# A change to a kernel

A Trainium2 kernel in raw Bass. Each change is traced through the code before it is run; then its result is given, and at the end why.

## The inputs

From the reference program:

~~~python
D_MODEL = 1024
BATCH = 1
SEQ = 1024
DEPTH = 2
DEC_BATCH = 8
DEC_SEQ = 4
PAST_LEN = 512
PAGE_SIZE = 128
N_MIXERS = 2
N_A_LAYERS = (DEPTH + 1) // 2
N_B_LAYERS = DEPTH // 2
N_HEADS = 8
HEAD_DIM = D_MODEL // N_HEADS
N_KV_HEADS = 2
GROUP = N_HEADS // N_KV_HEADS
IDX_HEADS = 8
IDX_DIM = 64
TOPK_MAX = 256
Q_BLOCK = 128
POOL_WINDOWS = (2, 4, 8, 16)
N_POOL_GROUPS = len(POOL_WINDOWS)
POOL_GROUP_DIM = D_MODEL // N_POOL_GROUPS
POOL_STATE = max(POOL_WINDOWS) - 1
D_FF = 4 * D_MODEL
RMS_EPS = 1e-6
Q_W = N_HEADS * HEAD_DIM
KV_W = N_KV_HEADS * HEAD_DIM
QI_W = IDX_HEADS * IDX_DIM
PROJ_SPLITS = (Q_W, Q_W + KV_W, Q_W + 2 * KV_W, Q_W + 2 * KV_W + QI_W, Q_W + 2 * KV_W + QI_W + IDX_DIM)
D_PROJ = Q_W + 2 * KV_W + QI_W + IDX_DIM + IDX_HEADS
kernel_name = 'dsa_pool_hybrid_step'
_drawn_inputs = setup_inputs
def setup_inputs(seed: int = 0) -> dict:
    key = jax.random.key(seed)
    ks = jax.random.split(key, 24)
    f32 = jnp.float32
    n_pages = PAST_LEN // PAGE_SIZE
    n_used = DEC_BATCH * n_pages
    n_pool = n_used + n_used // 4
    def nrm(k, shape, s):
        return jax.random.normal(k, shape, f32) * s
    page_table = jax.random.permutation(ks[6], n_pool)[:n_used].reshape(DEC_BATCH, n_pages).astype(jnp.int32)
    return {
        'x_prompt': nrm(ks[0], (BATCH, SEQ, D_MODEL), 1.0),
        'x_sample': nrm(ks[1], (DEC_BATCH, DEC_SEQ, D_MODEL), 1.0),
        'cache_k': nrm(ks[2], (N_A_LAYERS, n_pool, PAGE_SIZE, N_KV_HEADS, HEAD_DIM), 1.0),
        'cache_v': nrm(ks[3], (N_A_LAYERS, n_pool, PAGE_SIZE, N_KV_HEADS, HEAD_DIM), 1.0),
        'cache_kidx': nrm(ks[4], (N_A_LAYERS, n_pool, PAGE_SIZE, IDX_DIM), 1.0),
        'state_pool': nrm(ks[5], (N_B_LAYERS, DEC_BATCH, POOL_STATE, D_MODEL), 1.0),
        'page_table': page_table,
        'c_prompt': nrm(ks[7], (BATCH, D_MODEL), 1.0),
        'c_sample': nrm(ks[8], (DEC_BATCH, D_MODEL), 1.0),
        'norm_mix_g': 1.0 + nrm(ks[9], (DEPTH, D_MODEL), 0.05),
        'norm_ffn_g': 1.0 + nrm(ks[10], (DEPTH, D_MODEL), 0.05),
        'w_mod': nrm(ks[11], (DEPTH, D_MODEL, 6 * D_MODEL), 0.5 * D_MODEL ** -0.5),
        'b_mod': nrm(ks[12], (DEPTH, 6 * D_MODEL), 0.02),
        'dsa_w_in': nrm(ks[13], (N_A_LAYERS, D_MODEL, D_PROJ), D_MODEL ** -0.5),
        'dsa_w_o': nrm(ks[14], (N_A_LAYERS, N_HEADS * HEAD_DIM, D_MODEL), (N_HEADS * HEAD_DIM) ** -0.5),
        'pool_w': nrm(ks[15], (N_B_LAYERS, N_POOL_GROUPS, POOL_GROUP_DIM, POOL_GROUP_DIM), POOL_GROUP_DIM ** -0.5),
        'pool_scale': 1.0 + nrm(ks[16], (N_B_LAYERS, D_MODEL), 0.1),
        'w_up': nrm(ks[17], (DEPTH, D_MODEL, D_FF), D_MODEL ** -0.5),
        'w_down': nrm(ks[18], (DEPTH, D_FF, D_MODEL), D_FF ** -0.5),
        'final_norm_g': 1.0 + nrm(ks[19], (D_MODEL,), 0.05),
    }
def setup_inputs(seed=0):
    import zlib
    import numpy as np
    out = dict(_drawn_inputs(seed))
    spreads = {}
    factors = {}
    for name, (base, spread) in spreads.items():
        noise = np.random.default_rng([zlib.crc32(name.encode()), seed]).standard_normal(out[name].shape)
        drawn = base * np.exp(spread * noise) if base else spread * noise
        out[name] = __import__('jax').numpy.asarray(drawn.astype(out[name].dtype))
    for name, factor in factors.items():
        out[name] = (out[name] * factor).astype(out[name].dtype)
    return out
~~~

## The kernel

This version passes the check below. Parts that the changes do not touch are left out, as marked.

~~~python
from contextlib import ExitStack
import numpy as np
import concourse.bass as bass
from concourse import mybir
ALU = mybir.AluOpType
ACT = mybir.ActivationFunctionType
F32 = mybir.dt.float32
F32R = mybir.dt.float32r
I32 = mybir.dt.int32
D = 1024
SEQ = 1024
NB = 8
DT = 4
# ... lines 14 to 16 left out
HEADS = 8
HD = 128
KV = 2
GROUP = HEADS // KV
IH = 8
# ... lines 22 to 28 stand in the diff
KT8 = D // P
NS = NB * DT
ROWS = SEQ + NS
NC = 3
CW = ROWS // NC
LASTP = SEQ - 2 * CW
TILES = SEQ // P
NVEC = 6 * KT8
UNIT = KT8 * P
# ... lines 38 to 40 left out
SC_IDX = ID ** -0.5
# ... lines 42 to 47 left out
LATE, EARLY = slice(0, 4), slice(4, 7)
LATE_V, LATE_A, EARLY_A, EARLY_V = [0, 1], [2, 3], [4, 5], 6
SIGNED = slice(2, 6)
S_COL = COL_OF[None]
BITS = 31
# ... lines 53 to 59 stand in the diff
U_MLP1 = U_POOL + 2
G_IN = 0
G_O = G_IN + 3 * N_IN
# ... lines 63 to 91 left out
def hybrid_step(nc, x_prompt, x_sample, cache_k, cache_v, cache_kidx, state_pool, page_table, c_prompt, c_sample,
# ... lines 93 to 95 left out
    with ctx:
# ... lines 97 to 100 left out
        def sb(name, shape, dt=F32):
            offset = top[0]
            top[0] = (offset + 4 * int(np.prod(shape[1:])) + 31) // 32 * 32
            return at(name, shape, dt, offset)
# ... lines 105 to 120 left out
        wiq = sb("wiq", [P, TILES, IH])
        x = sb("x", [P, KT8, ROWS])
        wraw = sb("wraw", [P, 2, UNIT])
        whi = sb("whi", [P, 2, UNIT], F32R)
        wlo = sb("wlo", [P, 2, UNIT], F32R)
        r1 = top[0]
        hhi = sb("hhi", [P, KT8, ROWS], F32R)
        hlo = sb("hlo", [P, KT8, ROWS], F32R)
        s1 = top[0]
        qt = sb("qt", [P, HEADS, ROWS])
        kt = sb("kt", [P, KV, ROWS])
        vr = sb("vr", [P, TILES + 1, KW])
# ... lines 133 to 139 stand in the diff
        xrow = put("xrow", [P, 4, D])
        sqx = put("sqx", [P, 2, KT8, P])
        vrow = put("vrow", [P, 2, P])
        crow = put("crow", [9, D])
# ... lines 144 to 149 left out
        hf = put("hf", [P, KT8, ROWS])
# ... lines 151 to 221 left out
        def bank(i):
            return pair[i // 2][:, i % 2, :]
# ... lines 224 to 233 left out
        def sem(name):
            return ctx.enter_context(nc.semaphore(name))
# ... lines 236 to 238 left out
        raw_in = [sem(f"raw_in{i}") for i in range(2)]
# ... lines 240 to 243 left out
        hi_ready, lo_ready = sem("hi_ready"), sem("lo_ready")
        up_ready, up_empty = sem("up_ready"), sem("up_empty")
        down_ready, down_empty = sem("down_ready"), sem("down_empty")
        square_done, hid_square, hid_ready = sem("square_done"), sem("hid_square"), sem("hid_ready")
        sqx_ready, acc_done = sem("sqx_ready"), sem("acc_done")
        acc_first, sq_ready, sq_used = sem("acc_first"), sem("sq_ready"), sem("sq_used")
# ... lines 250 to 257 stand in the diff
        kir_in = [sem(f"kir_in{i}") for i in range(2)]
        ki_upper, ki_rest, q_upper, q_rest = (sem(n) for n in ("ki_upper", "ki_rest", "q_upper", "q_rest"))
# ... lines 260 to 278 left out
        ext_ready, pooled_done, pooled_hi = sem("ext_ready"), sem("pooled_done"), sem("pooled_hi")
        srow_in, srow_t, srow_done = sem("srow_in"), sem("srow_t"), sem("srow_done")
# ... lines 281 to 287 stand in the diff
            return counts[key]
        def chain(eng, ins, key, signal):
# ... lines 290 to 292 left out
        def load_pages(sp, dst, cache, signal, b):
            for n in range(PAGES):
                sp.dma_start(dst[:, n, :], cache[0, bass.ds(page(sp, b, n), 1)].rearrange(
# ... lines 296 to 323 left out
        def mod_bias(dve, n, src):
            layer, m = MOD_LIST[n]
            dve.wait_ge(mod_t, n + 1)
            dve.tensor_tensor(mod[:, layer, 2 * m:2 * m + 2, :], src[:, 0:18].rearrange("p (a b) -> p a b", a=2),
                              bmod[:, NVEC * layer + 2 * m:NVEC * layer + 2 * m + 2].unsqueeze(2)
                              .to_broadcast([P, 2, 9]), ALU.add).then_inc(mod_done, 1)
        def finish_mod(dve, layer, halves):
# ... lines 331 to 336 left out
            if layer == 1:
                a = mod[:, 1, 16:24, :]
# ... lines 339 to 351 stand in the diff
            act.wait_ge(raw_in[slot], landed)
            if free is not None:
                act.wait_ge(*free)
            act.activation(whi[:, slot, :], wraw[:, slot, :], ACT.Copy).then_inc(hi_ready, 1)
        def split_unit_lo(pool, u, slot):
            pool.wait_ge(hi_ready, u + 1)
            pool.tensor_tensor(wlo[:, slot, :], wraw[:, slot, :], whi[:, slot, :], ALU.subtract).then_inc(lo_ready, 1)
        FIRST = [(0, 0), (1, 0), (0, 1), (1, 1), (0, 2), (1, 2)]
        def norm_rows(pe, sn):
            def ready(c, k):
                pe.wait_ge(lo_done, 24 * sn + 8 * c + k + 1)
                if c == 2 and k == 0:
                    pe.wait_ge(hs_done, sn + 1)
            return ready
        def products(pe, out, slot, w, cols, ks, hi, lo, c, ready=None):
            wh = whi[:, slot, :].rearrange("p (k c) -> p k c", c=w)
            wl = wlo[:, slot, :].rearrange("p (k c) -> p k c", c=w)
            r = slice(c * CW, (c + 1) * CW)
            for n, (kw, kr) in enumerate(ks):
                if ready is not None:
                    ready(c, kr)
                a, b = wh[:, kw, cols], wl[:, kw, cols]
                pe.matmul(out, a, hi[:, kr, r], start=(n == 0), stop=False)
                pe.matmul(out, a, lo[:, kr, r], start=False, stop=False)
                last = pe.matmul(out, b, hi[:, kr, r], start=False, stop=(n == len(ks) - 1))
            return last
        def residual(dve, g, c, d, layer, gate):
            dve.wait_ge(down_ready, g + 1)
            dve.wait_ge(down_empty, g)
# ... lines 381 to 392 left out
            ins.then_inc(down_empty, 1)
            return False
        def residual_end(dve, gate_count, d):
            dve.wait_ge(gated, gate_count)
            xs = x[:, d, SEQ:ROWS]
            dve.tensor_tensor(xs, xs, small[:, 32:64], ALU.add).then_inc(down_empty, 1)
        acc_rows = acc[:, :, :].rearrange("p c w -> p (c w)")
        split_norms = {0: 0, 1: 1, 3: 2}
        T_BASE = (0, 25, 74)
        def square(act, n, d, c):
            src = x[:, d, c * CW:(c + 1) * CW]
            if d == 0:
                act.activation(acc[:, c, :], src, ACT.Square).then_inc(acc_first, 1)
# ... lines 406 to 409 left out
            act.activation(sq[:, i % 4, :], src, ACT.Square).then_inc(sq_ready, 1)
# ... lines 411 to 420 left out
        def norm_tensor(pe, n):
            for t, r in enumerate(ROW0):
                if n:
                    pe.wait_ge(sq_used, 21 * n - 2 + (r + P - 1) // CW)
# ... lines 425 to 442 left out
        def norm_spread(pe, n):
            for t in range(TILES + 1):
                pe.wait_ge(diag_ready, (TILES + 1) * n + t + 1)
                out = wide(3)[:, t * P:(t + 1) * P] if t < TILES else bank(5)[:, 0:NS]
                src = diag[:, t, :] if t < TILES else diag[:, t, P - NS:P]
                pe.matmul(out, cst[:, C_1:C_1 + P], src, start=True, stop=True).then_inc(root_mm, 1)
# ... lines 449 to 451 left out
        def sample_scaled(dve, n, layer, shift, dst):
# ... lines 453 to 455 left out
            for t in range(DT):
                src = four(ts[:])[:, :, :, t]
# ... lines 458 to 475 left out
        def split_rows_scalar(act, n, layer, shift):
            tb = T_BASE[split_norms[n]]
            for i in range(24):
                if i == 16:
                    act.wait_ge(t_ready, tb + 17)
                    act.activation(hhi[:, :, SEQ:ROWS], ts[:], ACT.Copy).then_inc(hh_ready, 1)
# ... lines 482 to 510 left out
        with nc.Block() as block:
            @block.sync
            def _(sp):
# ... lines 514 to 520 left out
                def load_x(i):
                    if i >= 4:
                        sp.wait_ge(xt_ready, i - 3)
                    src = x_prompt[0, i * P:(i + 1) * P, :] if i < TILES else x_sample.rearrange("b t d -> (b t) d")
                    sp.dma_start(xrow[0:src.shape[0], i % 4, :], src).then_inc(xrow_in[i % 4], 16)
# ... lines 526 to 529 left out
                for i, src in enumerate((norm_mix_g, norm_ffn_g)):
                    sp.dma_start(vrow[16 * i:16 * i + 16, 0, :],
                                 src.rearrange("l (a b) -> (l a) b", b=P)).then_inc(vrow_in, 16)
# ... lines 533 to 537 left out
                    load_mod(i)
                for i in range(4, TILES + 1):
                    load_x(i)
# ... lines 541 to 548 stand in the diff
                pe.wait_ge(crow_in, 32)
                for k in range(KT8):
# ... lines 551 to 584 left out
            def _(act):
                act.wait_ge(crow_t, 1)
                act.activation(cexp[:], bank(6)[:, 0:72], ACT.Exp, scale=-1.0).then_inc(cexp_done, 1)
                for i in range(TILES + 1):
                    act.wait_ge(xt_ready, i + 1)
                    n = P if i < TILES else NS
                    act.activation(x[:, :, i * P:i * P + n],
                                   wide(i % 2).rearrange("p (k c) -> p k c", k=KT8)[:, :, 0:n],
                                   ACT.Copy).then_inc(xt_done, 1)
# ... lines 594 to 626 left out
                dve.wait_ge(mod_done, NH)
                finish_mod(dve, 0, (0,))
# ... lines 629 to 642 stand in the diff
                sp.wait_ge(out_st, 16)
                sp.wait_ge(vs_st, 16)
            @block.scalar
            def _(act):
# ... lines 647 to 649 left out
                def rows_of_v(s):
                    act.wait_ge(vt_t, s + 1)
                    g, i = divmod(s, 2)
                    if s < 4:
                        act.activation(vr[:, 4 * i:4 * i + 4, g * P:(g + 1) * P],
                                       bank(6 + s % 2).rearrange("p (i c) -> p i c", i=4), ACT.Copy).then_inc(vr_done, 1)
                    else:
                        g = s - 4
                        act.activation(vr[0:NS, TILES, g * P:(g + 1) * P], bank(6 + s % 2)[0:NS, 0:P],
                                       ACT.Copy).then_inc(vr_done, 1)
# ... lines 660 to 675 left out
            def _(pe):
                def rows_of_v(s):
                    pe.wait_ge(down_empty, 6)
                    if s >= 2:
                        pe.wait_ge(vr_done, s - 1)
                    g, i = divmod(s, 2)
                    if s < 4:
                        for a in range(4):
                            t = 4 * i + a
                            ins = pe.transpose(bank(6 + s % 2)[:, a * P:(a + 1) * P], vt[:, g, t * P:(t + 1) * P], ident)
                    else:
                        ins = pe.transpose(bank(6 + s % 2)[0:NS, 0:P], vt[:, s - 4, SEQ:ROWS], ident)
                    ins.then_inc(vt_t, 1)
                norm_spread(pe, 0)
                pe.wait_ge(hi_ready, 2)
                pe.wait_ge(lo_ready, 2)
                for u, c in FIRST:
                    products(pe, bank(3 * (1 - u) + c)[:, 0:CW], u, P, slice(0, P), [(k, k) for k in range(KT8)],
                             hhi, hlo, c, ready=norm_rows(pe, 0)).then_inc(down_ready, 1)
# ... lines 695 to 701 stand in the diff
                        products(pe, bank(3 + c)[0:m, 0:CW], u % 2, P, slice(0, m),
                                 [(k, k) for k in range(KT8)], hhi, hlo, c).then_inc(down_ready, 1)
# ... lines 704 to 706 left out
            def _(dve):
                split_rows_vector(dve, 0, 0, 0)
                for p, (u, c) in enumerate(FIRST):
                    dve.wait_ge(down_ready, p + 1)
# ... lines 711 to 723 stand in the diff
            if n % 8 == 0 and 1 <= n // 8 <= NB + 1:
                index_steps.append(("sample", n // 8 - 1))
# ... lines 726 to 730 left out
        with nc.Block() as block:
            @block.sync
            def _(sp):
                sp.dma_start(ptb[:], page_table.rearrange("b (o n) -> o (b n)", o=1)).then_inc(pt_in, 16)
                sp.dma_start(qit[:], qi[ID:2 * ID, :, SEQ:ROWS]).then_inc(qit_in, 16)
# ... lines 736 to 743 left out
                for i in range(TILES + 1):
# ... lines 745 to 750 left out
                    sp.dma_start(ko, krow[0:n, i % 4, 0:KW]).then_inc(krow_st[i % 4], 16)
                    sp.dma_start(io, krow[0:n, i % 4, KW:KW + ID]).then_inc(krow_st[i % 4], 16)
# ... lines 753 to 768 left out
            def _(pool):
                for j in range(len(IDX_TILES)):
                    s = j % 2
                    pool.wait_ge(q_rest, 2 * j + 2)
                    pool.dma_start(qa[ID:P, s], moved[0:ID, s]).then_inc(q_moved[s], 16)
                    pool.dma_start(qb[0:ID, s], moved[ID:P, s]).then_inc(q_moved[s], 16)
            @block.tensor
            def _(pe):
                for i in range(TILES + 1):
# ... lines 778 to 784 left out
                    pe.transpose(o[0:n, KW + ID:KW + ID + IH], wi[0:IH, i * P:i * P + n],
                                 ident_of(IH)).then_inc(krow_t, 1)
# ... lines 787 to 846 left out
            def _(act):
                def upper(j):
# ... lines 849 to 853 left out
                    act.activation(qa[0:ID, s], qi[0:ID, :, r], ACT.Copy).then_inc(q_upper, 1)
                    act.activation(moved[ID:P, s], qi[ID:P, :, r], ACT.Copy).then_inc(q_upper, 1)
                act.activation(ki_hi[:], ki2[:, 0:SEQ], ACT.Copy).then_inc(ki_upper, 1)
                upper(0)
                upper(1)
                for i in range(TILES + 1):
# ... lines 860 to 864 left out
                    act.activation(krow[0:n, i % 4, :], bank(6 + i % 2)[0:n, 0:328], ACT.Copy).then_inc(krow_done, 1)
                for kind, n in index_steps:
                    if kind == "sample":
                        if n < NB:
# ... lines 869 to 871 left out
                            act.activation(kit[:, n % 2, :], bank(6)[0:ID, :], ACT.Copy).then_inc(kit_done, 1)
# ... lines 873 to 887 left out
            def _(dve):
                def rest(j):
                    s, t = j % 2, IDX_TILES[j]
                    r = slice(t * P, (t + 1) * P)
                    for half, (upper, dst) in enumerate(((qa, moved), (moved, qb))):
# ... lines 893 to 897 left out
                        dve.tensor_tensor(dst[a, s], qi[a, :, r], upper[a, s], ALU.subtract).then_inc(q_rest, 1)
                dve.wait_ge(ki_upper, 1)
                dve.tensor_tensor(ki_lo[:], ki2[:, 0:SEQ], ki_hi[:], ALU.subtract).then_inc(ki_rest, 1)
                rest(0)
                rest(1)
                for h in range(0, IH, 2):
                    dve.tensor_copy(qis[:, :, h * DT:(h + 1) * DT],
                                    qi[0:ID, h // 2, SEQ:ROWS].rearrange("p (b t) -> p b t", t=DT)).then_inc(qprep, 1)
# ... lines 906 to 909 left out
                for i in range(TILES):
                    dve.wait_ge(krow_done, i + 1)
                    dve.tensor_copy(wiq[:, i, :], krow[:, i % 4, KW + ID:KW + ID + IH]).then_inc(krow_wi, 1)
# ... lines 913 to 1160 left out
        with nc.Block() as block:
# ... lines 1162 to 1165 left out
            def _(pe):
# ... lines 1167 to 1189 left out
                def pv(b):
# ... lines 1191 to 1196 left out
                    for g in range(KV):
                        o = bank(0)[:, (2 * b + g) * 16:(2 * b + g + 1) * 16]
                        c0 = 32 * j + 16 * g
# ... lines 1200 to 1217 left out
            def _(act):
# ... lines 1219 to 1222 left out
                for g in range(2):
                    act.wait_ge(spt_t, g + 1)
                    act.activation(pts[:, g, 0:PAGES, :], bank(2 + 2 * g).rearrange("p (n c) -> p n c", n=PAGES),
                                   ACT.Copy).then_inc(spt_done, 1)
                    act.activation(pts[0:DT, g, PAGES, :], bank(3 + 2 * g)[0:DT, 0:P], ACT.Copy).then_inc(spt_done, 1)
            @block.vector
            def _(dve):
# ... lines 1230 to 1268 left out
                for g in range(KV):
                    src = bank(0)[:, 0:256].rearrange("p (b g r t) -> p g r b t", g=KV, r=GROUP, t=DT)[:, g]
                    for r in range(GROUP):
                        dve.tensor_copy(qt[:, GROUP * g + r, SEQ:ROWS].rearrange("p (b t) -> p b t", t=DT), src[:, r])
        qk_list = [(t, h) for t in range(TILES) for h in range(HEADS)]
        turn_list = [(t, h, a) for t, h in qk_list for a in range((t + 4) // 4)]
        with nc.Block() as block:
# ... lines 1276 to 1283 stand in the diff
            def _(pe):
                def qk(n):
# ... lines 1286 to 1289 left out
                    for s in range((L + 511) // 512):
                        w = min(512, L - 512 * s)
                        ins = pe.matmul(pair[1 + n % 2][:, s, 0:w], qt[:, h, t * P:(t + 1) * P],
                                        kt[:, h // GROUP, 512 * s:512 * s + w], start=True, stop=True)
# ... lines 1294 to 1324 left out
            def _(act):
                def copies(n):
                    t, h = qk_list[n]
                    for m, a in turns_of(n):
# ... lines 1329 to 1333 left out
                        act.activation(pt[q % 2][:, 4 * a:4 * a + k, (h % GROUP) * P:(h % GROUP + 1) * P],
                                       bank(6 + m % 2)[:, 0:k * P].rearrange("p (j c) -> p j c", j=k),
                                       ACT.Copy).then_inc(p_copied, 1)
# ... lines 1337 to 1354 left out
            def _(dve):
# ... lines 1356 to 1368 left out
                for n in range(N + AHEAD + 3):
                    if n < N:
# ... lines 1371 to 1381 left out
                        chain(dve, dve.tensor_tensor_reduce(ss[:, n % SR, 0:L], wide(1 + n % 2)[:, 0:L], mask, 1.0,
                                                            LEAST, ALU.add, ALU.max, small[:, n % SR:n % SR + 1]),
                              "v", vchain)
# ... lines 1385 to 1389 left out
                        take_pv(n - AHEAD - 3)
        with nc.Block() as block:
# ... lines 1392 to 1402 stand in the diff
                    split_unit_hi(act, u, u % 2, raw_count(u), (down_ready, 3 * (u - 1)))
                for k in range(KT8):
                    act.activation(hhi[:, k, :], qt[:, k, :], ACT.Copy).then_inc(split_hi, 1)
                for d in range(KT8):
                    u = U_O + d + 2
                    if u < U_MLP0:
                        split_unit_hi(act, u, u % 2, raw_count(u), (down_ready, 3 * (u - 1)))
                    for c in range(NC):
                        act.wait_ge(down_empty, G_O + 3 * d + c + 1)
                        square(act, 1, d, c)
            @block.gpsimd
            def _(pool):
                split_unit_lo(pool, U_O, 0)
                split_unit_lo(pool, U_O + 1, 1)
                for d in range(KT8):
                    u = U_O + d + 2
                    if u < U_MLP0:
                        split_unit_lo(pool, u, u % 2)
                    if d:
                        add_squares(pool, 1, d)
            @block.tensor
            def _(pe):
                def row_parts(c, k):
                    pe.wait_ge(vlo, k + 1)
                for u in range(U_O, U_MLP0):
                    pe.wait_ge(hi_ready, u + 1)
                    pe.wait_ge(lo_ready, u + 1)
                    for c in range(NC):
                        g = G_O + 3 * (u - U_O) + c
                        pe.wait_ge(down_empty, g - 2)
                        products(pe, bank(3 + c)[:, 0:CW], u % 2, P, slice(0, P),
                                 [(k, k) for k in range(KT8)], hhi, hlo, c,
                                 ready=row_parts if u == U_O and c == 0 else None).then_inc(down_ready, 1)
                norm_tensor(pe, 1)
            @block.vector
            def _(dve):
                for k in range(KT8):
                    dve.wait_ge(split_hi, k + 1)
                    dve.tensor_tensor(hlo[:, k, :], qt[:, k, :], hhi[:, k, :], ALU.subtract).then_inc(vlo, 1)
# ... lines 1442 to 1445 left out
        def mlp_block(layer, u0, g0, gates0):
            h0 = 12 * FB * layer
# ... lines 1448 to 1453 stand in the diff
                @block.sync
                def _(sp):
                    def up_src(first, k):
                        return w_up[layer, :, bass.ds(first + k * P, P)].rearrange("(k p) c -> p k c", p=P)
# ... lines 1458 to 1488 stand in the diff
                            done = 5 if k == 2 and isinstance(i, int) and i == 0 else 3 * (k - 1)
# ... lines 1490 to 1496 stand in the diff
                            act.wait_ge(hid_ready, i * 12 + (h0 + p - 2))
                        elif not isinstance(i, int):
                            act.wait_ge(hid_ready, i * 12 + (p - 2))
                        act.activation(relu[:, p % 3, :], up_bank(f, c, first)[:, 0:CW], ACT.Relu).then_inc(up_empty, 1)
                        act.wait_ge(up_empty, i * 12 + (h0 + p + 1))
                        act.activation(hidh[:, f, c * CW:(c + 1) * CW], relu[:, p % 3, :],
                                       ACT.Square).then_inc(square_done, 1)
                    def steps(i, ahead):
                        first = isinstance(i, int) and i == 0
                        behind = {4: 2, 5: 3, 8: 4, 11: 5} if first else {2: 2, 5: 3, 8: 4, 11: 5}
                        for p, (f, c) in enumerate(order_first if first else order):
# ... lines 1508 to 1518 left out
                    split_rows_scalar(act, n_in, layer, 24)
# ... lines 1520 to 1523 left out
                    for m in range(KT8):
                        for c in range(NC):
                            act.wait_ge(down_empty, 24 * (FB - 1) + g0 + 3 * m + c + 1)
                            square(act, n_out, m, c)
                @block.gpsimd
                def _(pool):
# ... lines 1530 to 1536 stand in the diff
                @block.tensor
                def _(pe):
                    def weights(i, k):
                        pe.wait_ge(hi_ready, i * 8 + (u0 + k + 1))
                        pe.wait_ge(lo_ready, i * 8 + (u0 + k + 1))
                    def steps(i, first):
                        if first:
                            weights(i, 1)
                        for p, (f, c) in enumerate(order_first if first else order):
                            if c == 0 and not (first and f < 2):
# ... lines 1547 to 1555 stand in the diff
                            for c in range(NC):
# ... lines 1557 to 1563 stand in the diff
                    steps(0, True)
                    with pe.Fori(1, FB) as i:
# ... lines 1566 to 1569 left out
                def _(dve):
                    def steps(i, first=False):
                        for p, (f, c) in enumerate(order_first if first else order):
# ... lines 1573 to 1578 left out
                            dve.tensor_tensor(hidl[:, f, c * CW:(c + 1) * CW], squ[:, p % 3, :],
                                              hidh[:, f, c * CW:(c + 1) * CW], ALU.subtract).then_inc(hid_ready, 1)
                        for m in range(KT8):
                            for c in range(NC):
                                if residual_at(i, 24, g0 + 3 * m + c, c, m):
                                    dve.wait_ge(gated, i * 8 + (gates0 + m + 1))
                                    xs = x[:, m, SEQ:ROWS]
                                    dve.tensor_tensor(xs, xs, small[:, 32:64], ALU.add).then_inc(down_empty, 1)
# ... lines 1587 to 1593 left out
        with nc.Block() as block:
# ... lines 1595 to 1604 left out
            def _(dve):
# ... lines 1606 to 1610 left out
                sample_scaled(dve, 2, 1, 0, hf[:, :, SEQ:ROWS])
        with nc.Block() as block:
            @block.sync
# ... lines 1614 to 1621 stand in the diff
                sp.dma_start(pool_p[0, 0], prow_p[:]).then_inc(out_st, 16)
                sp.wait_ge(out_st, 48)
            @block.scalar
            def _(act):
                for u in range(U_POOL, U_MLP1):
                    split_unit_hi(act, u, u % 2, raw_count(u), (down_ready, G_POOL))
                act.wait_ge(srow_t, 1)
                for a in range(2):
                    act.activation(exs[:, 4 * a:4 * a + 4, :, 0:PS],
                                   bank(a)[:, 0:480].rearrange("p (k b s) -> p k b s", k=4, b=NB),
                                   ACT.Copy).then_inc(srow_done, 1)
                def upper(d):
                    act.wait_ge(pooled_done, d + 1)
                    act.activation(hhi[:, d, :], pooled[:, d % 2, :], ACT.Copy).then_inc(pooled_hi, 1)
                act.wait_ge(ext_pad, 1)
                for d in range(KT8):
                    if d >= 2:
                        act.wait_ge(pooled_done, d - 1)
                    act.activation(ext[:, d % 2, 16:], hf[:, d, 0:SEQ], ACT.Copy).then_inc(ext_ready, 1)
                    if d >= 1:
                        upper(d - 1)
                    if d == 2:
                        act.wait_ge(pstate_t, 2)
                        act.activation(prow[:], wide(0)[0:120, :], ACT.Copy).then_inc(pstate_done, 1)
                    if d == 6:
                        act.wait_ge(out_st, 32)
                        act.activation(prow_p[:], wide(3)[0:PS, :], ACT.Copy).then_inc(pstate_done, 1)
                upper(KT8 - 1)
                for d in range(KT8):
                    for c in range(NC):
                        act.wait_ge(down_empty, G_POOL + 3 * d + c + 1)
                        square(act, 3, d, c)
            def windows(eng, d, key, signal):
                src, dst = ext[:, d % 2], ext[:, 2 + d % 2]
                for k in range(d // 2 + 1):
                    n = 1 << k
                    lo = 2 * n - 1
                    ins = eng.tensor_tensor(dst[:, lo:], src[:, lo:], src[:, lo - n:16 + SEQ - n], ALU.add)
# ... lines 1660 to 1663 left out
                    src, dst = dst, src
                return src
            @block.gpsimd
            def _(pool):
                pool.wait_ge(ext_pad, 1)
                for d in range(1, KT8, 2):
                    pool.wait_ge(ext_ready, d + 1)
                    windows(pool, d, "p", pchain)
                    if d < 5:
                        split_unit_lo(pool, U_POOL + d // 2, d // 2)
                for d in range(1, KT8):
                    add_squares(pool, 3, d)
            @block.tensor
            def _(pe):
                pe.wait_ge(srow_in, 16)
# ... lines 1679 to 1690 left out
                for a in range(2):
                    u = U_POOL + a
                    pe.wait_ge(hi_ready, u + 1)
                    pe.wait_ge(lo_ready, u + 1)
                    for d in range(4 * a, 4 * a + 4):
                        gl, m = divmod(d - 4 * a, 2)
                        pe.wait_ge(vlo, KT8 + d // 2 * 2 + 2)
                        for c in range(NC):
                            pe.wait_ge(down_empty, G_POOL + 3 * d + c - 2)
# ... lines 1700 to 1705 left out
            def _(dve):
# ... lines 1707 to 1719 left out
                for g in range(4):
# ... lines 1721 to 1730 left out
                    for d in (2 * g, 2 * g + 1):
                        dve.wait_ge(ext_ready, d + 1)
                        if d % 2 == 0:
                            src = windows(dve, d, "v", vchain)
                        else:
                            dve.wait_ge(win_done, d // 2 + 1)
                            src = ext[:, 3 if g % 2 == 0 else 1]
# ... lines 1738 to 1760 left out
        with nc.Block() as block:
# ... lines 1762 to 1783 left out
            def _(act):
                norm_root(act, 4)
                for i in range(TILES + 1):
# ... lines 1787 to 1790 left out
                    act.activation(yrow[0:n, i % 2, :], wide(i % 2)[0:n, :], ACT.Copy).then_inc(y_copied, 1)
            @block.sync
            def _(sp):
                for i in range(TILES + 1):
                    n = P if i < TILES else NS
                    sp.wait_ge(y_copied, i + 1)
                    dst = y_prompt[0, i * P:(i + 1) * P, :] if i < TILES else y_sample.rearrange("b t d -> (b t) d")
                    sp.dma_start(dst, yrow[0:n, i % 2, :]).then_inc(yst[i % 2], 16)
                sp.wait_ge(yst[0], 16 * 5)
                sp.wait_ge(yst[1], 16 * 4)
def u_in_cols(u):
    if u < 2:
# ... lines 1803 to 1823 stand in the diff
_OUTS = [(1, SEQ, D), (NB, DT, D), (1, 1, SEQ, KV, HD), (1, 1, SEQ, KV, HD), (1, 1, SEQ, ID), (1, 1, PS, D),
         (1, NB, DT, KV, HD), (1, NB, DT, KV, HD), (1, NB, DT, ID), (1, NB, PS, D)]
# ... lines 1826 to 1841 left out
~~~

## The check

Each version is built for the chip and then run in the instruction-level simulator with its race detector on. The run must end, and the outputs must be finite and agree with the reference within bounds. A version can fail by a data race, a semaphore race, a deadlock, NaN or inf, wrong values, a read of memory that it has not written, or a refusal by the build. The simulator fills memory that was never written with NaN and refuses most reads of bytes that still belong to an earlier tile.

## Change 1, to the kernel above

~~~diff
--- before.py
+++ after.py
@@ -22,7 +22,6 @@
 ID = 64
 TOPK = 256
 PS = 15
-FF = 4 * D
 QW, KW, IW = HEADS * HD, KV * HD, IH * ID
 EPS = 1e-6
 P = 128
@@ -53,7 +52,8 @@
 SR = 4
 AHEAD = 3
 FB = 8
-U_IN, N_IN = 0, 18
+U_IN, N_IN = 0, 17
+U_KIWI = 12
 U_O = U_IN + N_IN
 U_MLP0 = U_O + 8
 U_POOL = U_MLP0 + 8 * FB
@@ -133,7 +133,7 @@
         qi = sb("qi", [P, IH // 2, ROWS])
         kiwi = top[0]
         ki2 = sb("ki2", [P, ROWS])
-        wi = sb("wi", [IH, ROWS])
+        wi = sb("wi", [P, ROWS])
         vt = at("vt", [P, KV, ROWS], F32, kiwi)
         put = region(r1)
         mraw = put("mraw", [P, 4, KT8, 256])
@@ -250,8 +250,8 @@
         stat_mm, nr_ready, ny_ready, diag_ready, root_mm = (sem(n) for n in (
             "stat_mm", "nr_ready", "ny_ready", "diag_ready", "root_mm"))
         t_ready, hh_ready, hs_done, hf_ready = sem("t_ready"), sem("hh_ready"), sem("hs_done"), sem("hf_ready")
-        vchain, achain, pchain = sem("vchain"), sem("achain"), sem("pchain")
-        vt_t, vr_done = sem("vt_t"), sem("vr_done")
+        vchain, pchain = sem("vchain"), sem("pchain")
+        vt_t, vr_done, kiwi_moved = sem("vt_t"), sem("vr_done"), sem("kiwi_moved")
         out_st = sem("out_st")
         krow_t, krow_done, krow_wi = sem("krow_t"), sem("krow_done"), sem("krow_wi")
         krow_st = [sem(f"krow_st{i}") for i in range(4)]
@@ -281,7 +281,7 @@
         pstate_t, pstate_done = sem("pstate_t"), sem("pstate_done")
         y_t, y_copied = sem("y_t"), sem("y_copied")
         yst = [sem(f"yst{i}") for i in range(2)]
-        counts = {"v": 0, "a": 0, "p": 0}
+        counts = {"v": 0, "p": 0}
         def signalled(ins, key, signal):
             counts[key] += 1
             ins.then_inc(signal, 1)
@@ -339,13 +339,12 @@
                 ins = dve.tensor_tensor(a, a, gains[:, 40:48].unsqueeze(2).to_broadcast([P, 8, 9]), ALU.mult)
             chain(dve, ins, "v", vchain)
         def raw_count(u):
-            return 16 * (u // 2 + 1) + (16 if u % 2 == 0 and u >= 16 else 0)
-        def load_unit(sp, u, src, slot, first=False):
+            return 16 * (u // 2 + 1)
+        def load_unit(sp, u, dst, src, first=False):
             if not first:
                 sp.wait_ge(hi_ready, u - 1)
                 sp.wait_ge(lo_ready, u - 1)
-            for dst, s in src:
-                sp.dma_start(dst, s).then_inc(raw_in[slot], 16)
+            sp.dma_start(dst, src).then_inc(raw_in[u % 2], 16)
         def raw8(slot):
             return wraw[:, slot, :].rearrange("p (k c) -> p k c", k=KT8)
         def split_unit_hi(act, u, slot, landed, free):
@@ -541,8 +540,8 @@
                     if i < NH:
                         load_mod(i)
                 for u in range(2):
-                    load_unit(sp, u, [(raw8(u % 2), dsa_w_in[0, :, u_in_cols(u)].rearrange(
-                        "(k p) c -> p k c", p=P))], u % 2, first=True)
+                    load_unit(sp, u, raw8(u % 2), dsa_w_in[0, :, u_in_cols(u)].rearrange(
+                        "(k p) c -> p k c", p=P), first=True)
             @block.tensor
             def _(pe):
                 pe.wait_ge(cst_in, 16)
@@ -629,14 +628,14 @@
         with nc.Block() as block:
             @block.sync
             def _(sp):
-                for u in range(2, 16):
-                    load_unit(sp, u, [(raw8(u % 2), dsa_w_in[0, :, u_in_cols(u)].rearrange(
-                        "(k p) c -> p k c", p=P))], u % 2)
-                c0 = QW + 2 * KW + IW
-                kiw = dsa_w_in[0, :, c0:c0 + ID].rearrange("(k p) c -> p k c", p=P)
-                load_unit(sp, 16, [(raw8(0)[:, :, 0:ID], kiw), (raw8(0)[:, :, ID:2 * ID], kiw)], 0)
-                load_unit(sp, 17, [(raw8(1)[:, :, 0:IH],
-                                    dsa_w_in[0, :, c0 + ID:c0 + ID + IH].rearrange("(k p) c -> p k c", p=P))], 1)
+                for u in range(2, N_IN):
+                    cols = u_in_cols(u)
+                    load_unit(sp, u, raw8(u % 2)[:, :, 0:cols.stop - cols.start],
+                              dsa_w_in[0, :, cols].rearrange("(k p) c -> p k c", p=P))
+                sp.wait_ge(down_empty, G_IN + 3 * (U_KIWI + 1))
+                sp.dma_start(ki2[ID:P, :], ki2[0:ID, :]).then_inc(kiwi_moved, 16)
+                sp.dma_start(wi[0:IH, :], wi[ID:ID + IH, :]).then_inc(kiwi_moved, 16)
+                sp.wait_ge(kiwi_moved, 32)
                 sp.wait_ge(vr_done, 6)
                 sp.dma_start(v_p[0, 0].rearrange("(i p) g d -> p i (g d)", p=P), vr[:, 0:TILES, :]).then_inc(out_st, 16)
                 sp.dma_start(v_s[0].rearrange("b t g d -> (b t) (g d)"), vr[0:NS, TILES, :]).then_inc(vs_st, 16)
@@ -695,7 +694,7 @@
                 for u in range(2, N_IN):
                     pe.wait_ge(hi_ready, u + 1)
                     pe.wait_ge(lo_ready, u + 1)
-                    m = IH if u == 17 else P
+                    m = ID + IH if u == U_KIWI else P
                     for c in range(NC):
                         g = G_IN + 3 * u + c
                         pe.wait_ge(down_empty, g - 2)
@@ -711,13 +710,18 @@
                     dve.tensor_copy(vt[:, u, c * CW:(c + 1) * CW],
                                     bank(3 * (1 - u) + c)[:, 0:CW]).then_inc(down_empty, 1)
                 for u in range(2, N_IN):
-                    dst, m = u_in_dst(u, vt, kt, qt, qi, ki2, wi)
+                    dst = u_in_dst(u, kt, qt, qi)
                     for c in range(NC):
                         g = G_IN + 3 * u + c
+                        r = slice(c * CW, (c + 1) * CW)
                         dve.wait_ge(down_ready, g + 1)
-                        if u >= 16:
+                        if u == U_KIWI:
                             dve.wait_ge(vt_t, 6)
-                        dve.tensor_copy(dst[0:m, c * CW:(c + 1) * CW], bank(3 + c)[0:m, 0:CW]).then_inc(down_empty, 1)
+                            dve.tensor_copy(ki2[0:ID, r], bank(3 + c)[0:ID, 0:CW])
+                            ins = dve.tensor_copy(wi[ID:ID + IH, r], bank(3 + c)[ID:ID + IH, 0:CW])
+                        else:
+                            ins = dve.tensor_copy(dst[:, r], bank(3 + c)[:, 0:CW])
+                        ins.then_inc(down_empty, 1)
         logit_list = [(t, h, c) for t in IDX_TILES for h in range(IH) for c in range((P * (t + 1) + 511) // 512)]
         index_steps = []
         for n in range(len(logit_list)):
@@ -1276,8 +1280,8 @@
             @block.sync
             def _(sp):
                 for u in range(U_O, U_O + 2):
-                    load_unit(sp, u, [(raw8(u % 2), dsa_w_o[0, :, (u - U_O) * P:(u - U_O + 1) * P].rearrange(
-                        "(k p) c -> p k c", p=P))], u % 2)
+                    load_unit(sp, u, raw8(u % 2), dsa_w_o[0, :, (u - U_O) * P:(u - U_O + 1) * P].rearrange(
+                        "(k p) c -> p k c", p=P))
             def turns_of(n):
                 return [(m, a) for m, (t, h, a) in enumerate(turn_list) if (t, h) == qk_list[n]]
             @block.tensor
@@ -1392,11 +1396,11 @@
             @block.sync
             def _(sp):
                 for u in range(U_O + 2, U_MLP0):
-                    load_unit(sp, u, [(raw8(u % 2), dsa_w_o[0, :, (u - U_O) * P:(u - U_O + 1) * P].rearrange(
-                        "(k p) c -> p k c", p=P))], u % 2)
+                    load_unit(sp, u, raw8(u % 2), dsa_w_o[0, :, (u - U_O) * P:(u - U_O + 1) * P].rearrange(
+                        "(k p) c -> p k c", p=P))
                 for k in range(2):
-                    load_unit(sp, U_MLP0 + k, [(raw8(k), w_up[0, :, k * P:(k + 1) * P].rearrange(
-                        "(k p) c -> p k c", p=P))], k)
+                    load_unit(sp, U_MLP0 + k, raw8((U_MLP0 + k) % 2), w_up[0, :, k * P:(k + 1) * P].rearrange(
+                        "(k p) c -> p k c", p=P))
             @block.scalar
             def _(act):
                 for u in range(U_O, U_O + 2):
@@ -1448,6 +1452,8 @@
             n_in, n_out = 2 * layer + 1, 2 * layer + 2
             order = [(f, c) for f in range(4) for c in range(NC)]
             order_first = FIRST + order[6:]
+            def slot(k):
+                return (u0 + k) % 2
             def up_bank(f, c, first):
                 return bank(3 + c if first and f == 1 else c)
             with nc.Block() as block:
@@ -1458,31 +1464,32 @@
                     def down_src(first, k):
                         return w_down[layer, bass.ds(first, 512), k * 256:(k + 1) * 256].rearrange(
                             "(k p) c -> p k c", p=P)
-                    def load(u_wait, slot, dst, src):
+                    def load(u_wait, s, dst, src):
                         sp.wait_ge(hi_ready, u_wait)
                         sp.wait_ge(lo_ready, u_wait)
-                        sp.dma_start(dst, src).then_inc(raw_in[slot], 16)
-                    def raw4(slot):
-                        return wraw[:, slot, :].rearrange("p (k c) -> p k c", k=4)
+                        sp.dma_start(dst, src).then_inc(raw_in[s], 16)
+                    def raw4(s):
+                        return wraw[:, s, :].rearrange("p (k c) -> p k c", k=4)
                     def steps(i, ks):
                         for k in ks:
                             u = u0 + k - 1
                             if k < 4:
-                                load(i * 8 + u, k % 2, raw8(k % 2), up_src(i * 512, k))
+                                load(i * 8 + u, slot(k), raw8(slot(k)), up_src(i * 512, k))
                             else:
-                                load(i * 8 + u, k % 2, raw4(k % 2), down_src(i * 512, k - 4))
+                                load(i * 8 + u, slot(k), raw4(slot(k)), down_src(i * 512, k - 4))
                     steps(0, range(2, 8))
                     with sp.Fori(1, FB) as i:
                         steps(i, range(8))
                     if layer == 0:
                         for k in range(2):
-                            load(U_POOL + k - 1, k, wraw[:, k, :].rearrange("p (g k c) -> p g k c", g=2, k=2),
+                            s = (U_POOL + k) % 2
+                            load(U_POOL + k - 1, s, wraw[:, s, :].rearrange("p (g k c) -> p g k c", g=2, k=2),
                                  pool_w[0, 2 * k:2 * k + 2].rearrange("g (k p) c -> p g k c", p=P))
                 @block.scalar
                 def _(act):
                     def unit(i, k):
                         landed = raw_count(u0 + k)
-                        act.wait_ge(raw_in[k % 2], i * 64 + landed)
+                        act.wait_ge(raw_in[slot(k)], i * 64 + landed)
                         if k < 2:
                             act.wait_ge(down_ready, i * 24 + (g0 - 6 + 6 * k))
                         elif k < 6:
@@ -1490,7 +1497,7 @@
                             act.wait_ge(up_ready, i * 12 + (h0 + done))
                         else:
                             act.wait_ge(down_ready, i * 24 + (g0 + 6 * (k - 5)))
-                        act.activation(whi[:, k % 2, :], wraw[:, k % 2, :], ACT.Copy).then_inc(hi_ready, 1)
+                        act.activation(whi[:, slot(k), :], wraw[:, slot(k), :], ACT.Copy).then_inc(hi_ready, 1)
                     def hidden(i, p, f, c, first):
                         act.wait_ge(up_ready, i * 12 + (h0 + p + 1))
                         if h0 + p >= 3:
@@ -1530,7 +1537,7 @@
                     with pool.Fori(0, FB) as i:
                         for k in range(8):
                             pool.wait_ge(hi_ready, i * 8 + (u0 + k + 1))
-                            pool.tensor_tensor(wlo[:, k % 2, :], wraw[:, k % 2, :], whi[:, k % 2, :],
+                            pool.tensor_tensor(wlo[:, slot(k), :], wraw[:, slot(k), :], whi[:, slot(k), :],
                                                ALU.subtract).then_inc(lo_ready, 1)
                     for m in range(1, KT8):
                         add_squares(pool, n_out, m)
@@ -1547,9 +1554,10 @@
                                 weights(i, f)
                             if not (first and p < 6):
                                 pe.wait_ge(up_empty, i * 12 + (h0 + p - 2))
-                            products(pe, up_bank(f, c, first)[:, 0:CW], f % 2, P, slice(0, P),
+                            products(pe, up_bank(f, c, first)[:, 0:CW], slot(f), P, slice(0, P),
                                      [(k, k) for k in range(KT8)], hhi, hlo, c,
-                                     ready=norm_rows(pe, split_norms[n_in]) if first and p < 6 else None).then_inc(up_ready, 1)
+                                     ready=norm_rows(pe, split_norms[n_in]) if first and p < 6 else None
+                                     ).then_inc(up_ready, 1)
                         for m in range(KT8):
                             if m % 2 == 0:
                                 weights(i, 4 + m // 2)
@@ -1557,7 +1565,7 @@
                                 if m == 0:
                                     pe.wait_ge(hid_ready, i * 12 + (h0 + 10 + c))
                                 pe.wait_ge(down_empty, i * 24 + (g0 + 3 * m + c - 2))
-                                products(pe, bank(3 + c)[:, 0:CW], (m // 2) % 2, 256,
+                                products(pe, bank(3 + c)[:, 0:CW], slot(4 + m // 2), 256,
                                          slice((m % 2) * P, (m % 2 + 1) * P), [(k, k) for k in range(4)],
                                          hidh, hidl, c).then_inc(down_ready, 1)
                     norm_spread(pe, n_in)
@@ -1614,8 +1622,8 @@
             def _(sp):
                 sp.dma_start(srow[:], state_pool[0].rearrange("b s d -> (b s) d")).then_inc(srow_in, 16)
                 for k in range(2):
-                    load_unit(sp, U_MLP1 + k, [(raw8(k), w_up[1, :, k * P:(k + 1) * P].rearrange(
-                        "(k p) c -> p k c", p=P))], k)
+                    load_unit(sp, U_MLP1 + k, raw8((U_MLP1 + k) % 2), w_up[1, :, k * P:(k + 1) * P].rearrange(
+                        "(k p) c -> p k c", p=P))
                 sp.wait_ge(pstate_done, 1)
                 sp.dma_start(pool_s[0].rearrange("b s d -> (b s) d"), prow[:]).then_inc(out_st, 16)
                 sp.wait_ge(pstate_done, 2)
@@ -1803,21 +1811,20 @@
         c = QW + KW + u * P
     elif u < 4:
         c = QW + (u - 2) * P
-    elif u < 12:
+    elif u < U_KIWI:
         c = (u - 4) * P
+    elif u == U_KIWI:
+        c = QW + 2 * KW + IW
+        return slice(c, c + ID + IH)
     else:
-        c = QW + 2 * KW + (u - 12) * P
+        c = QW + 2 * KW + (u - U_KIWI - 1) * P
     return slice(c, c + P)
-def u_in_dst(u, vt, kt, qt, qi, ki2, wi):
-    if u < 2:
-        return vt[:, u, :], P
+def u_in_dst(u, kt, qt, qi):
     if u < 4:
-        return kt[:, u - 2, :], P
-    if u < 12:
-        return qt[:, u - 4, :], P
-    if u < 16:
-        return qi[:, u - 12, :], P
-    return (ki2[:, :], P) if u == 16 else (wi[:, :], IH)
+        return kt[:, u - 2, :]
+    if u < U_KIWI:
+        return qt[:, u - 4, :]
+    return None if u == U_KIWI else qi[:, u - U_KIWI - 1, :]
 _INS = ['x_prompt', 'x_sample', 'cache_k', 'cache_v', 'cache_kidx', 'state_pool', 'page_table', 'c_prompt', 'c_sample',
         'norm_mix_g', 'norm_ffn_g', 'w_mod', 'b_mod', 'dsa_w_in', 'dsa_w_o', 'pool_w', 'pool_scale', 'w_up', 'w_down',
         'final_norm_g']
~~~

### Trace

1. The hunks, in diff order.
 - Constants: `FF` goes; `N_IN` goes from 18 to 17 and `U_KIWI = 12` is new. So `U_O` = 17, `U_MLP0` = 25, `U_POOL` = 89, `U_MLP1` = 91.
 - `wi` becomes `[P, ROWS]`.
 - Semaphores: `achain` goes, `kiwi_moved` arrives, and key "a" of `counts` goes.
 - `raw_count` loses its extra 16. `load_unit` takes one dst and one src and signals `raw_in[u % 2]`.
 - First loads: the new call form.
 - Input block: units 2..16 are loaded in one loop, then two SBUF-to-SBUF DMAs fill `ki2[64:128]` and `wi[0:8]`.
 - PE: m = 72 at unit 12. DVE: two copies at unit 12.
 - w_o and first w_up loads: slot by unit parity.
 - MLP: `slot(k) = (u0 + k) % 2` on the sync, scalar, gpsimd and tensor queues.
 - Pool block: only the w_up loads change.
 - `u_in_cols` and `u_in_dst`: the new unit order.

2. Space and aliasing. A row of `ki2` or `wi` takes 1056 * 4 = 4224 bytes. `sb` multiplies `shape[1:]` only, so `wi` takes the same bytes as before. `vt` at `kiwi` takes 8448 bytes, exactly over both. The layout does not move.

3. Columns. Unit 12 gives c = 1024 + 512 + 512 = 2048, slice 2048..2120, which is 64 kidx columns and then 8 weights. Unit 13 starts at 1536 and unit 16 ends at 2048. `qi[:, u - 13, :]` covers 0..3. These agree with `PROJ_SPLITS`.

4. Unit 12 weights. The load fills columns 0:72 of each k in slot 0. The split copies the whole slot, and columns 72:128 still hold unit 10, which was loaded in full. The product uses `slice(0, 72)` only, so nothing unwritten is read.

5. Can the copies into `ki2` and `wi` overwrite `vt` too early? `dve.wait_ge(vt_t, 6)` stands before them, so the transposes of all six `rows_of_v` calls are done. The PE call of `rows_of_v` inside the unit loop is in left-out lines. Whether all six calls come before PE's wait at unit 13 cannot be read here, so no verdict is drawn from it.

6. The first of the two copies has no increment. Does `down_empty` cover it? The second reads PSUM starting at partition 64, where the first started at 0. By the Trainium skill's VectorE page, an instruction whose start quadrant differs from the last read of that memory is held until every earlier Vector instruction has finished. The increment on the second therefore follows the first's completion. Source and destination both start at 64, which is legal.

7. The moves. `sp.wait_ge(down_empty, 39)` is 3 * 13, so units 0..12 are evacuated. Both DMAs signal `kiwi_moved`, and the full 32 is awaited before the block ends. Readers of `ki2[64:128]` and `wi[0:IH]` come in the next block. This closes.

8. Raw counts. With one DMA per unit, slot u % 2 has received u // 2 + 1 loads once unit u lands: unit 16 needs 9 * 16 = 144 on slot 0, unit 17 needs 144 on slot 1, and unit 89 needs 45 * 16 = 720 on slot 1. The MLP adds four loads per slot per trip, hence i * 64. The counts hold, provided every user takes slot u % 2.

9. Does every user take it? `U_O` was 26 - 8 = 18, even, and is now 17, odd. The w_o load puts unit 17 in `raw8(1)` and unit 18 in `raw8(0)`. Scalar does `split_unit_hi(act, u, u % 2, ...)`: unit 17 in slot 1, unit 18 in slot 0. PE reads `u % 2`. The gpsimd lines of that block lie outside every hunk and still say `split_unit_lo(pool, U_O, 0)` and `split_unit_lo(pool, U_O + 1, 1)`. Their literals are the old parity.

10. Running those by hand. Scalar copies unit 17 into `whi[:, 1, :]`, and `hi_ready` reaches 18. It goes on to unit 18. Its free condition is `down_ready` >= 3 * 17 = 51, already met by the input block's 17 units, so once `raw_in[0]` >= 160 it writes `whi[:, 0, :]`. Gpsimd's first call waits only for `hi_ready` >= 18 and reads `wraw[:, 0, :]` and `whi[:, 0, :]`. Nothing orders that read against scalar's write of the same `whi[:, 0, :]`; the ordering would need `hi_ready` 19. Nor does gpsimd wait on `raw_in[0]`, so no wait of its own covers the DMA of unit 18 into `wraw[:, 0, :]`.

11. The consumer side. The first call raises `lo_ready` to 18, having written `wlo[:, 0, :]`. PE at u = 17 waits `hi_ready` 18 and `lo_ready` 18, then reads `wlo[:, 1, :]`. Gpsimd's second call, after `hi_ready` 19, writes `wlo[:, 1, :]` with only the next increment behind it. PE's other waits are `down_empty` and `vlo`, from DVE; neither involves gpsimd. This is a second unordered pair. PE may also read `wlo[:, 1, :]` for unit 17 before it holds that unit's low part.

12. Could a block boundary close it? Both splits, the gpsimd subtract and the PE products are in one `nc.Block()`, so no barrier stands between them. From d = 0 the loop uses `u % 2`, so only the first two units are misplaced here.

13. Other literal slots. In the pool block, `split_unit_lo(pool, U_POOL + d // 2, d // 2)` uses slot 0 for unit 89 and slot 1 for unit 90, while load and scalar use slots 1 and 0. It is the same fault again, later. The slot that PE's products take there is in left-out lines. The MLP block is converted throughout.

14. No wait becomes unreachable: `hi_ready` and `lo_ready` still rise once per unit, so the kernel runs on into the fault. The low parts could also spoil values, but the unordered accesses of steps 10 and 11 exist on every schedule and are met in the w_o block, before any output is compared. The forecast is a data race on `whi[:, 0, :]` or `wlo[:, 1, :]`.

Verdict before the run: it fails with a data race (chance of passing: 3 in 100).

### Result

The version failed with a data race.

~~~text
RaceCondition: Single-core race (core 0)
READ(wraw_64) without proper synchronization with prior op WRITE(wraw_64) that updates raw_in0 to 160, but this READ only waited on raw_in0 >= 144. The prior op is SDMA packets on HWDGE queue of SP (qSPDynamicHW) engines 0,1,2,3,4,5,6,7,8,9,10,11,12,13,14,15 (#204 on engine 0).
Prior Instruction I-7187 :  SP DMACopy wait:S[lo_ready]>=17 out=[dt.float32@wraw_64_set:[[2048, 128], [128, 8], [1, 128]]] in=[dt.float32@in_dsa_w_o_dram_set+128:[[1024, 128], [131072, 8], [1, 128]]] queue=qSPDynamicHW mode=Copy oob_is_err=True cce_op=AluOpType.bypass single_packet=False ant_dge_precooked=True  update:S[raw_in0]+=16
Current Instruction I-9072 :  PL TensorTensor wait:S[hi_ready]>=18 out=[dt.float32r@wlo_66_set:[[2048, 128], [1, 1024]]] in=[dt.float32@wraw_64_set:[[2048, 128], [1, 1024]], dt.float32r@whi_65_set:[[2048, 128], [1, 1024]]] op=AluOpType.subtract  update:S[lo_ready]++1
~~~

## Trying a fix

Step 10 found this. I-9072 is `split_unit_lo(pool, U_O, 0)`, waiting `hi_ready` >= 18 and covered only to `raw_in0` 144, unit 16; I-7187 loads unit 18 there, raising it to 160. Both split calls need unit parity, as does step 13's pool-block call.

~~~diff
--- before.py
+++ after.py
@@ -1417,6 +1417,6 @@
             @block.gpsimd
             def _(pool):
-                split_unit_lo(pool, U_O, 0)
-                split_unit_lo(pool, U_O + 1, 1)
+                split_unit_lo(pool, U_O, U_O % 2)
+                split_unit_lo(pool, U_O + 1, (U_O + 1) % 2)
                 for d in range(KT8):
                     u = U_O + d + 2
@@ -1679,5 +1679,5 @@
                     windows(pool, d, "p", pchain)
                     if d < 5:
-                        split_unit_lo(pool, U_POOL + d // 2, d // 2)
+                        split_unit_lo(pool, U_POOL + d // 2, (U_POOL + d // 2) % 2)
                 for d in range(1, KT8):
                     add_squares(pool, 3, d)
~~~

Units 17 and 18 now split in slots 1 and 0, units 89 and 90 likewise, matching the loads and scalar's copies, so `hi_ready` u + 1 covers each read and `lo_ready` each product. No count or byte changes. The remaining risk is the left-out PE product of the pool block: a literal slot `a` there would take the wrong unit. Its neighbour `u = U_POOL + a` makes `u % 2` likely, but not certain. Chance of passing: 77 in 100.

The patched version passed the check.

The pass agrees with unit parity in all three split calls, with no count changed. It cures the fault and gives up nothing of the change; the patched version was not run on a chip. The forecast guessed at the slot of PE's products in the pool block, in left-out lines; passing fits `u % 2` there. The pool-block hunk was not tested alone, so the run does not prove it separately.

## Why change 1 failed

The rule comes from the code: the gpsimd queue waits on no `raw_in` and borrows scalar's wait through `hi_ready`, which holds only if unit and slot agree. Before the change `U_O` was 18, so literals 0 and 1 equalled `u % 2`.

A chip would likely be harmed (not run): the Trainium skill's DMA page counts data as landed only at the full increment, and `wlo` slot 1 may still lack unit 17's low part.

The trace in hindsight. The forecast named the right kind of failure. Step 9 decided it by finding the two literals outside every hunk; step 10 gave the pair reported, saying that "no wait of its own covers the DMA of unit 18 into `wraw[:, 0, :]`", and its 160 and 51 recount correctly.

Step 14 is false in its buffer: "a data race on `whi[:, 0, :]` or `wlo[:, 1, :]`"; the message names `wraw_64`, slot 0.

Step 12 weighs only accesses inside the w_o block and omits that the DMA was issued in the block before.

Step 5 leaves one point to left-out lines, and so does step 13 for the slot of PE's products; the fault that step 13 names stands on printed lines and was not reached in the failing run. The patched version mends it too. Its pass clears step 5's open point in the simulator and agrees there with steps 6 and 7, with nothing settled about the chip.

To carry over. When a constant that numbers the weight units changes parity, search every queue, unchanged lines too, for literal slot numbers, and check that the slot read is the one that the awaited semaphore count vouches for.
